# A change to a kernel

A Trainium2 kernel in Tile for eight cores. Each change is traced through the code before it is run; then its result is given, and at the end why.

## The inputs

From the reference program:

~~~python
D_MODEL = 1024
BATCH = 1
SEQ = 256
DEPTH = 1
D_FF = 2816
A_HEADS = 8
A_HEAD_DIM = 64
A_WIDTH = A_HEADS * A_HEAD_DIM
MOBA_BLOCK = 256
MOBA_TOPK = 3
Q_CHUNK = 64
G_GROUPS = 8
G_CHUNK = 128
G_WIDTH = 512
G_GROUP_DIM = G_WIDTH // G_GROUPS
IN_WIDTH = 3 * A_WIDTH + 2 * G_WIDTH
N_BRANCHES = 2
EPS = 1e-6
kernel_name = "hybrid_moba_gmlp_macaron_block"
_drawn_inputs = setup_float32
def setup_float32(seed: int = 0) -> dict:
    key = jax.random.key(0)
    ks = jax.random.split(key, 24)
    L, D = DEPTH, D_MODEL
    def w(k, shape, fan_in, mult=1.0):
        return jax.random.normal(k, shape, jnp.float32) * (mult * fan_in ** -0.5)
    def gain(k, shape):
        return 1.0 + 0.05 * jax.random.normal(k, shape, jnp.float32)
    def bias(k, shape, s=0.02):
        return s * jax.random.normal(k, shape, jnp.float32)
    return {
        "x": jax.random.normal(ks[0], (BATCH, SEQ, D), jnp.float32),
        "ffn1_norm": gain(ks[1], (L, D)),
        "ffn1_w_gate": w(ks[2], (L, D, D_FF), D),
        "ffn1_w_up": w(ks[3], (L, D, D_FF), D),
        "ffn1_w_down": w(ks[4], (L, D_FF, D), D_FF),
        "mix_norm": gain(ks[5], (L, D)),
        "w_in": w(ks[6], (L, D, IN_WIDTH), D),
        "gmlp_ln_g": gain(ks[7], (L, G_WIDTH)),
        "gmlp_ln_b": bias(ks[8], (L, G_WIDTH)),
        "gmlp_w_s": w(ks[9], (L, G_GROUPS, G_CHUNK, G_CHUNK), G_CHUNK, 0.5),
        "gmlp_b_s": 1.0 + bias(ks[10], (L, G_GROUPS, G_CHUNK), 0.05),
        "w_branch_attn": w(ks[11], (L, A_WIDTH, D), A_WIDTH),
        "w_branch_gmlp": w(ks[12], (L, G_WIDTH, D), G_WIDTH),
        "w_gate": w(ks[13], (L, D, N_BRANCHES * D), D),
        "b_gate": bias(ks[14], (L, N_BRANCHES * D)),
        "w_out": w(ks[15], (L, D, D), D),
        "ffn2_norm": gain(ks[16], (L, D)),
        "ffn2_w_gate": w(ks[17], (L, D, D_FF), D),
        "ffn2_w_up": w(ks[18], (L, D, D_FF), D),
        "ffn2_w_down": w(ks[19], (L, D_FF, D), D_FF),
        "final_norm": gain(ks[20], (D,)),
    }
def setup_float32(seed=0):
    import zlib
    import numpy as np
    out = dict(_drawn_inputs(seed))
    spreads = {}
    factors = {'gmlp_ln_g': 8.0,
     'gmlp_ln_b': 34.678,
     'gmlp_b_s': 3.592,
     'b_gate': 8.0,
     'ffn2_norm': 3.061}
    for name, (base, spread) in spreads.items():
        noise = np.random.default_rng([zlib.crc32(name.encode()), seed]).standard_normal(out[name].shape)
        drawn = base * np.exp(spread * noise) if base else spread * noise
        out[name] = __import__('jax').numpy.asarray(drawn.astype(out[name].dtype))
    for name, factor in factors.items():
        out[name] = (out[name] * factor).astype(out[name].dtype)
    return out
def setup_inputs():
    return {k: jnp.asarray(v).astype(jnp.bfloat16) for k, v in setup_float32(0).items()}
~~~

## The kernel

This version passes the check below.

~~~python
import ml_dtypes
import numpy as np
import concourse.bass as bass
from concourse import mybir
BF = mybir.dt.bfloat16
F32 = mybir.dt.float32
I32 = mybir.dt.int32
AF = mybir.ActivationFunctionType
OP = mybir.AluOpType
AX = mybir.AxisListType
ET = mybir.EngineType
C8 = ("core_a", "core_b", "hbm")
EPS = 1e-6
P = 128
CH = (128, 128, 96)
W = 4
def input_shard_spec():
    return {
        "ffn1_w_gate": (None, None, C8),
        "ffn1_w_up": (None, None, C8),
        "ffn1_w_down": (None, C8, None),
        "gmlp_ln_g": (None, C8),
        "gmlp_ln_b": (None, C8),
        "gmlp_w_s": (None, C8, None, None),
        "gmlp_b_s": (None, C8, None),
        "w_branch_attn": (None, None, C8),
        "w_branch_gmlp": (None, None, C8),
        "w_out": (None, None, C8),
        "ffn2_norm": (None, C8),
        "ffn2_w_gate": (None, None, C8),
        "ffn2_w_up": (None, None, C8),
        "ffn2_w_down": (None, None, C8),
        "final_norm": (C8,),
    }
def kernel(tc, ins, outs):
    nc = tc.nc
    G = [list(range(8))]
    eye_d = nc.inline_tensor(np.eye(P, dtype=np.float32).astype(ml_dtypes.bfloat16), name="cst_eye")
    with (
        tc.sbuf_pool(name="w", bufs=1) as wp,
        tc.sbuf_pool(name="s", bufs=1) as sp,
        tc.psum_pool(name="ps", bufs=8) as pp,
        tc.manual_schedule(engines={ET.PE, ET.Activation, ET.DVE, ET.SP, ET.Pool}),
    ):
        def bank(name, shape=(P, 512), dt=F32):
            return pp.tile(list(shape), dt, name=name, tag="b")
        def sb(name, shape, dt=BF):
            return sp.tile(shape, dt, name=name)
        def mm(out, lhsT, rhs, start, stop):
            nc.tensor.matmul(out, lhsT, rhs, start=start, stop=stop, skip_group_check=True)
        V, A, PL = nc.vector, nc.scalar, nc.gpsimd
        def after(ins_, on):
            tc.add_manual_dep(ins_.ins, on.ins.name,
                              mybir.DependencyInfo(mybir.DependencyClass.Sync, mybir.DependencyReason.DATA),
                              reason="load order")
        epsc = sb("epsc", [P, 1], F32)
        V.memset(epsc[:], EPS)
        mhalf = sb("mhalf", [P, 16], F32)
        V.memset(mhalf[:], -0.5)
        def rsqrt(out, v):
            PL.tensor_tensor(out, v, mhalf[:, 0:v.shape[1]], OP.pow)
        queued = []
        def ld(window=None, **kw):
            e = nc.sync.dma_start(**kw)
            if window is not None and len(queued) >= window:
                after(e, queued[-window])
            queued.append(e)
            return e
        LNEXP, SILU, GELU = "natural_log_exp_and_others", "silu_and_others", "gelu_apprx_tanh_and_others"
        x_in = ins["x"][0].rearrange("(a p) d -> p a d", p=P)
        x = sb("x", [P, 2, 1024])
        ones_1 = sb("ones_1", [P, P])
        V.memset(ones_1[:], 1.0)
        grow = sb("grow", [8, 128])
        PL.dma_start(out=grow[:], in_=ins["ffn1_norm"][0].rearrange("(k p) -> k p", p=P))
        ident_t = sb("ident", [P, P])
        ident = ident_t[:]
        PL.affine_select(ident, ones_1[:], [[-1, P]], OP.is_equal, 0.0, base=0, channel_multiplier=1)
        ld(out=x[:, :, 0:256], in_=x_in[:, :, 0:256])
        A.dma_start(out=x[:, :, 256:512], in_=x_in[:, :, 256:512])
        ld(out=x[:, :, 512:1024], in_=x_in[:, :, 512:1024])
        A.preload_act_table_set(SILU)
        wg1 = wp.tile([P, 8, 352], BF, name="wg1")
        wu1 = wp.tile([P, 8, 352], BF, name="wu1")
        for k, m in ((0, 1), (1, 2), (3, 2), (5, 3)):
            for t, n in ((wg1, "ffn1_w_gate"), (wu1, "ffn1_w_up")):
                ld(out=t[:, k:k + m, :], in_=ins[n][0, 128 * k:128 * k + 128 * m, :].rearrange("(k p) f -> p k f", p=P))
        wd1 = wp.tile([P, 3, 1024], BF, name="wd1")
        pid = nc.partition_id()
        own = sb("own", [P, 16])
        for c in range(3):
            if c == 2:
                ld(out=own[:], in_=eye_d[:, bass.ds(pid * 16, 16)])
            ld(out=wd1[0:CH[c], c, :], in_=ins["ffn1_w_down"][0, 128 * c:128 * c + CH[c], :])
        rows = sb("rows", [16, 128])
        V.memset(rows[:], 0.0)
        PL.dma_start(out=rows[0:8], in_=ins["mix_norm"][0].rearrange("(k p) -> k p", p=P))
        PL.dma_start(out=rows[8:9], in_=ins["ffn2_norm"][0:1, :])
        PL.dma_start(out=rows[9:11], in_=ins["b_gate"][0].rearrange("(j f) -> j f", j=2)[:, bass.ds(pid * 128, 128)])
        bsr = sb("bsr", [1, 128])
        PL.dma_start(out=bsr[:], in_=ins["gmlp_b_s"][0])
        frow_parts = [(64 * i, 64, ins["gmlp_ln_b"][0:1, :]) for i in range(2)]
        frow_parts.append((128, 128, ins["final_norm"].rearrange("(o f) -> o f", o=1)))
        frow_parts.append((256, 64, ins["gmlp_ln_g"][0:1, :]))
        ws = sb("ws", [P, P])
        ld(out=ws[:], in_=ins["gmlp_w_s"][0, 0])
        caus = sb("caus", [P, P])
        triu = sb("triu", [P, P])
        zeros = sb("zeros", [P, P])
        frow = sb("frow", [1, 320])
        lnb = sb("lnb", [P, P])
        gf = sb("gf", [P, P])
        win = wp.tile([P, 8, 5, 64], BF, name="win")
        def ld_in(j, src, k, n, window=None):
            return ld(window, out=win[:, k:k + n, j, :],
                      in_=ins["w_in"][0, 128 * k:128 * k + 128 * n].rearrange("(k p) (j f) -> p k j f", p=P, j=5)[:, :, src, bass.ds(pid * 64, 64)])
        for j, src in ((2, 4), (0, 2), (1, 3)):
            ld_in(j, src, 0, 8)
        for k in (0, 4):
            ld_in(3, 0, k, 4)
        wgt = wp.tile([P, 8, 2, 128], BF, name="wgt")
        def ld_gate(j, k, n):
            return ld(W + 2, out=wgt[:, k:k + n, j, :],
                      in_=ins["w_gate"][0, 128 * k:128 * k + 128 * n].rearrange("(k p) (j f) -> p k j f", p=P, j=2)[:, :, j, bass.ds(pid * 128, 128)])
        r1 = [[sb(f"r1{a}{h}", [P, 512]) for h in range(2)] for a in range(2)]
        nT = [sb(f"nT{a}", [P, 8, 16, 8]) for a in range(2)]
        rsA = sb("rsA", [P, 2, 8, 16], F32)
        h1o = sb("h1o", [P, 2, 8, 16], F32)
        stA = sb("stA", [P, 8, 2, 6], F32)
        cAa = sb("cAa", [64, 2, 8, 128])
        cAg = sb("cAg", [P, 2, 8, 128])
        mA = [sb(f"mA{a}", [P, 8, 128]) for a in range(2)]
        hA = [sb(f"hA{a}", [P, 8, 128]) for a in range(2)]
        sqA = [sb(f"sqA{a}", [P, 8], F32) for a in range(2)]
        HA = [[sb(f"HA{a}{c}", [P, 8, 128]) for c in range(3)] for a in range(2)]
        yA = [sb(f"yA{a}", [P, 8, 128]) for a in range(2)]
        ysA = [sb(f"ysA{a}", [P, 8], F32) for a in range(2)]
        shared = [*r1[0], *r1[1], *nT, rsA, h1o, stA, cAa, cAg, *mA, *hA, *sqA, *HA[0], *HA[1], *yA, *ysA]
        wz = sb("wz", [P, 512])
        V.memset(wz[:], 0.0)
        ones_b = sb("ones_b", [P, P])
        V.memset(ones_b[:], 1.0 / 1024)
        ones_f = sb("ones_f", [P, P], F32)
        V.memset(ones_f[:], 1.0)
        one_c = sb("one_c", [P, 1])
        V.memset(one_c[:], 1.0)
        one_r = sb("one_r", [1, P])
        V.memset(one_r[:], 1.0)
        eps8 = sb("eps8", [P, 1], F32)
        V.memset(eps8[:], EPS / 8)
        epsy = sb("epsy", [P, 8], F32)
        V.memset(epsy[:], EPS / 2)
        def warm(n, name, cols=512):
            b = bank(name)
            for _ in range(n):
                mm(b[:, 0:cols], wz[:, 0:128], wz[:, 0:cols], True, True)
        with tc.collective(replica_groups=G, shared_outs=[t[:] for t in shared], sems=32) as cc:
            sems = iter(cc.sems)
            def bcast(out, in_, acq, **kw):
                s = next(sems)
                inc = cc.remote_dma_broadcast_einops(out, in_, remote_sem=s, **kw)
                cc.wait_inc(s, inc, acquire=[acq])
            warm(4, "wm0")
            hT1 = sb("hT1", [P, 2, 3, 128])
            hid1 = sb("hid1", [P, 2, 352])
            sg1 = sb("sg1", [P, 2, 352])
            xT = sb("xT", [P, 8, 256])
            ss = sb("ss", [P, 2], F32)
            sh = sb("sh", [P, 3, 2], F32)
            junk = sb("junk", [P, 1024])
            junk2 = sb("junk2", [P, 1024])
            tp = [bank(f"tp{i}", (P, 1024), BF) for i in range(4)]
            tpk = [tp[k % 4][:, 256 * (k // 4):256 * (k // 4) + 256] for k in range(8)]
            gps = tp[0][:, 512:520]
            def ssq_x(i, lo, hi):
                V.scalar_tensor_tensor(junk2[:, lo:hi], x[:, 0, lo:hi], 1.0 / 1024, x[:, 0, lo:hi], OP.mult, OP.mult, accum_out=sh[:, i, 0:1])
                A.activation(junk[:, lo:hi], x[:, 1, lo:hi], AF.Square, scale=1.0 / 32, accum_out=sh[:, i, 1:2])
            g1 = sb("g1", [P, 8], F32)
            def xt(k):
                for a in range(2):
                    nc.tensor.transpose(tpk[k][:, 128 * a:128 * a + 128], x[:, a, 128 * k:128 * k + 128], ident)
            def xt_out(k):
                if k % 2 == 0:
                    V.tensor_scalar(xT[:, k, :], tpk[k], g1[:, k:k + 1], None, OP.mult)
                else:
                    A.activation(xT[:, k, :], tpk[k], AF.Copy, scale=g1[:, k:k + 1])
            gu = [[bank(f"gu{a}{j}", (P, 352)) for j in range(2)] for a in range(2)]
            def hid_mm(a, j, k):
                mm(gu[a][j][:], xT[:, k, 128 * a:128 * a + 128], (wg1, wu1)[j][:, k, :], k == 0, k == 7)
            ssq_x(0, 0, 256)
            xt(0)
            xt(1)
            nc.tensor.transpose(gps, grow[:], ident[0:8, 0:8])
            xt(2)
            xt(3)
            V.tensor_copy(g1[:], gps)
            for k in range(4):
                xt_out(k)
            ssq_x(1, 256, 512)
            for k in range(4, 8):
                xt(k)
            ssq_x(2, 512, 1024)
            xt_out(4)
            xt_out(5)
            V.tensor_tensor(ss[:], sh[:, 0], sh[:, 1], OP.add)
            V.scalar_tensor_tensor(ss[:], ss[:], EPS, sh[:, 2], OP.add, OP.add)
            rx = sb("rx", [P, 2], F32)
            rsqrt(rx[:], ss[:])
            xt_out(6)
            xt_out(7)
            cols = sb("cols", [P, 16], F32)
            hb = sb("hb", [P, 2], F32)
            g2h = sb("g2h", [P, 1], F32)
            idf = sb("idf", [P, P], F32)
            id2 = sb("id2", [P, P], F32)
            PL.tensor_copy(idf[:], ident)
            PL.tensor_scalar(id2[:], ident, 2.0, None, OP.mult)
            for k in range(5):
                for a in range(2):
                    for j in range(2):
                        hid_mm(a, j, k)
            rps = bank("rps", (P, 16), BF)
            nc.tensor.transpose(rps[:], rows[:], ident[0:16, 0:16])
            V.tensor_copy(cols[:], rps[:])
            V.tensor_scalar(hb[:], cols[:, 9:11], 0.5, None, OP.mult)
            V.tensor_scalar(g2h[:], cols[:, 8:9], 0.5, None, OP.mult)
            p1 = sb("p1", [P, 2, 1024])
            hp = {}
            sel = sb("sel", [P, 16])
            self_ = sb("self", [P, 16], F32)
            V.tensor_reduce(self_[:], ident.rearrange("p (r t) -> p t r", t=16), AX.X, OP.add)
            V.tensor_scalar(sel[:], self_[:], 0.5, None, OP.mult)
            for lo, n, src in frow_parts:
                PL.dma_start(out=frow[:, lo:lo + n], in_=src)
            PL.memset(zeros[:], 0.0)
            PL.affine_select(caus[:], zeros[:], [[-1, P]], OP.is_ge, -1e30, base=0, channel_multiplier=1)
            PL.affine_select(triu[:], ones_1[:], [[1, P]], OP.is_ge, 0.0, base=0, channel_multiplier=-1)
            def silu1(a):
                A.activation(sg1[:, a], gu[a][0][:], AF.Silu, scale=rx[:, a:a + 1])
            def swig(a):
                for lo, hi in ((0, 256), (256, 352)):
                    V.scalar_tensor_tensor(hid1[:, a, lo:hi], gu[a][1][:, lo:hi], rx[:, a:a + 1], sg1[:, a, lo:hi], OP.mult, OP.mult)
            def hid_t(a):
                hp[a, 0] = bank(f"hp{a}0", (P, 2, 128), BF)
                hp[a, 1] = bank(f"hp{a}1", (96, 128), BF)
                for c in range(2):
                    nc.tensor.transpose(hp[a, 0][:, c, :], hid1[:, a, 128 * c:128 * c + 128], ident)
                nc.tensor.transpose(hp[a, 1][:], hid1[:, a, 256:352], ident)
                V.tensor_copy(hT1[:, a, 0:2, :], hp[a, 0][:])
                if a:
                    A.copy(hT1[0:96, a, 2, :], hp[a, 1][:])
                else:
                    V.tensor_copy(hT1[0:96, a, 2, :], hp[a, 1][:])
            def down(a, h, i, on_act):
                d = bank(f"d{a}{h}{i}", (P, 256))
                col = 512 * h + 256 * i
                for c in range(3):
                    m = CH[c]
                    mm(d[:], hT1[0:m, a, c, :], wd1[0:m, c, col:col + 256], c == 0, c == 2)
                if on_act:
                    e = A.copy(p1[:, a, col:col + 256], d[:])
                else:
                    e = V.tensor_copy(p1[:, a, col:col + 256], d[:])
                if i:
                    bcast(r1[a][h][:], p1[:, a, 512 * h:512 * h + 512], r1[a][h][:], rearrange="R (S p) f -> S (R p) f")
                return e
            for a in range(2):
                for j in range(2):
                    for k in range(5, 8):
                        if (a, j, k) == (1, 1, 7):
                            silu1(0)
                            silu1(1)
                            A.preload_act_table_set(LNEXP)
                            swig(0)
                            hid_t(0)
                        hid_mm(a, j, k)
            swig(1)
            o = [[bank(f"o{a}{i}", (P, 8, 16)) for i in range(a + 1)] for a in range(2)]
            def residual(a):
                for i in range(a + 1):
                    for k in range(8):
                        mm(o[a][i][:, k, :], x[:, a, 128 * k:128 * k + 128], own[:], k == 0, False)
            residual(0)
            down(0, 0, 0, False)
            gates = [down(0, 0, 1, True)]
            hid_t(1)
            gates.append(down(0, 1, 0, False))
            down(0, 1, 1, True)
            gates.append(down(1, 0, 0, False))
            down(1, 0, 1, True)
            gates.append(down(1, 1, 0, False))
            down(1, 1, 1, True)
            after(ld_in(4, 1, 0, 4), gates[0])
            after(ld_in(4, 1, 4, 4), gates[1])
            after(ld_gate(0, 0, 2), gates[2])
            wsT = sb("wsT", [P, P])
            h1 = sb("h1", [P, 2, 8, 16], F32)
            n1 = sb("n1", [P, 2, 16, 8])
            sq1 = sb("sq1", [P, 2, 8, 16])
            def own_add(a, h):
                for ob in o[a]:
                    for k in range(4 * h, 4 * h + 4):
                        mm(ob[:, k, :], r1[a][h][:, 128 * (k % 4):128 * (k % 4) + 128], sel[:], False, True)
            def own_sum(a):
                own_add(a, 1)
                g = V.tensor_tensor(n1[:, a].rearrange("p t k -> p k t"), o[a][0][:],
                                    cols[:, 0:8].unsqueeze(2).to_broadcast([P, 8, 16]), OP.mult)
                bcast(nT[a][:].rearrange("p r t k -> p r (t k)"), n1[:, a].rearrange("p t k -> p (t k)"), nT[a][:],
                      repeat="R p f -> S p R f")
                A.activation(sq1[:, a], o[a][-1][:], AF.Square)
                return g
            msl = sb("msl", [P, 2, 16], F32)
            def own_norm(a):
                ms = bank(f"ms{a}", (P, 16))
                for k in range(8):
                    mm(ms[:], ones_b[:], sq1[:, a, k, :], k == 0, k == 7)
                rsb = sb(f"rsb{a}", [P, 16], F32)
                A.activation(msl[:, a], ms[:], AF.Ln, bias=epsc[:])
                A.activation(rsb[:], msl[:, a], AF.Exp, scale=-0.5)
                bcast(rsA[:, a], rsb[:], rsA[:, a], repeat="R p f -> S p R f")
            own_add(0, 0)
            gate_a = own_sum(0)
            after(ld_gate(0, 2, 2), gate_a)
            residual(1)
            wtp = bank("wtp", (P, P), BF)
            nc.tensor.transpose(wtp[:], ws[:], ident)
            V.tensor_tensor(wsT[:], wtp[:], triu[:], OP.mult)
            frp = bank("frp", (P, 320))
            mm(frp[:], one_r[:], frow[:], True, True)
            V.tensor_copy(lnb[:], frp[:, 0:128])
            V.tensor_copy(gf[:], frp[:, 128:256])
            lngB = sb("lngB", [P, 64])
            V.tensor_copy(lngB[:], frp[:, 256:320])
            own_add(1, 0)
            own_norm(0)
            V.tensor_copy(h1[:, 0], o[0][0][:])
            mx = bank("mx", (P, P))
            mm(mx[:], lnb[:], wsT[:], True, False)
            mm(mx[:], one_r[:], bsr[:], False, False)
            warm(1, "wmc", 256)
            gate_b = own_sum(1)
            after(ld_gate(0, 4, 2), gate_b)
            for j, k, n in ((0, 6, 2), (1, 0, 3), (1, 3, 3)):
                ld_gate(j, k, n)
            wg2 = wp.tile([P, 8, 352], BF, name="wg2")
            wu2 = wp.tile([P, 8, 352], BF, name="wu2")
            def ld_ffn2(lo, hi, gate=None):
                for i in range(lo, hi):
                    t, n = ((wg2, "ffn2_w_gate"), (wu2, "ffn2_w_up"))[i // 4]
                    k = i % 4 * 2
                    e = ld(W + 2 if gate is None else W, out=t[:, k:k + 2, :],
                           in_=ins[n][0, 128 * k:128 * k + 256, :].rearrange("(k p) f -> p k f", p=P))
                    if gate is not None and i == lo:
                        after(e, gate)
            def nTk(a, k):
                return nT[a][:].rearrange("p r t k -> p (r t) k")[:, :, k]
            vt = sb("vt", [P, 2, 64])
            uv = sb("uv", [P, 2, 128], F32)
            st = sb("st", [P, 2, 6], F32)
            qT = sb("qT", [64, 256])
            kT = sb("kT", [64, 256])
            nmx = sb("nmx", [P, 2], F32)
            rsum = sb("rsum", [P, 2], F32)
            pr = sb("pr", [P, 2, 256])
            prn = sb("prn", [P, 2, 256])
            prT = sb("prT", [P, 2, 2, 128])
            gr = sb("gr", [P, 2, 256], F32)
            tg = sb("tg", [P, 2, 256], F32)
            z1, qk = [None, None], [None, None]
            rc = sb("rc", [P, 2], F32)
            rsv = rsA[:].rearrange("p a r t -> p (a r t)")
            rcj = sb("rcj", [P, 2, 128], F32)
            def z_mm(a):
                z1[a] = bank(f"z1{a}", (P, 192))
                for k in range(8):
                    mm(z1[a][:, 64 * a:192], nTk(a, k), win[:, k, a:3, :], k == 0, k == 7)
            def v_mm():
                vp = bank("vp", (P, 64))
                for k in range(8):
                    mm(vp[:], nTk(1, k), win[:, k, 0, :], k == 0, k == 7)
                return vp
            def r_col(a):
                return V.scalar_tensor_tensor(rcj[:, a], rsv[:, 128 * a:128 * a + 128], 1.0, idf[:], OP.mult, OP.mult, accum_out=rc[:, a:a + 1])
            def gelu(a):
                for j in (1, 0):
                    A.activation(uv[:, a, 64 * j:64 * j + 64], z1[a][:, 64 * j + 64:64 * j + 128], AF.Gelu_apprx_tanh, scale=rc[:, a:a + 1])
            def v_scaled(a, src):
                V.tensor_scalar(vt[:, a, :], src, rc[:, a:a + 1], None, OP.mult)
            def stats(a):
                V.bn_stats(st[:, a, :], uv[:, a, 64:128])
            def qk_mm(a):
                qk[a] = bank(f"qk{a}", (P, 128))
                for k in range(8):
                    mm(qk[a][:], win[:, k, 3:5, :], nTk(a, k), k == 0, k == 7)
            def k_out(a):
                tok = slice(128 * a, 128 * a + 128)
                V.tensor_tensor(kT[:, tok], qk[a][64:128, :], rsv[64:128, tok], OP.mult)
            def q_out(a):
                tok = slice(128 * a, 128 * a + 128)
                return V.scalar_tensor_tensor(qT[:, tok], qk[a][0:64, :], 0.125, rsv[0:64, tok], OP.mult, OP.mult)
            gp = [bank(f"gp{j}", (P, 256)) for j in range(2)]
            def gate_mm(j, a, ks=range(8)):
                for k in ks:
                    mm(gp[j][:, 128 * a:128 * a + 128], wgt[:, k, j, :], nTk(a, k), k == 0 and a == 0, k == 7 and a == 1)
            s = [None, None]
            def mask(a):
                s[a] = bank(f"s{a}")
                mm(s[a][:, 128 * a:128 * a + 128], ident, caus[:], True, False)
            def scores(a):
                n = 128 * (a + 1)
                for b in range(a + 1):
                    mm(s[a][:, 128 * b:128 * b + 128], qT[:, 128 * a:n], kT[:, 128 * b:128 * b + 128], False, b == a)
            def smax(a):
                V.reduce_max(nmx[:, a:a + 1], s[a][:, 0:128 * (a + 1)], AX.X, negate=True)
            def probs(a):
                n = 128 * (a + 1)
                A.activation(pr[:, a, 0:n], s[a][:, 0:n], AF.Exp, bias=nmx[:, a:a + 1], accum_out=rsum[:, a:a + 1])
            mv = sb("mv", [P, 2, 2], F32)
            uT = sb("uT", [P, P], F32)
            utp = bank("utp", (P, P))
            cT = sb("cT", [P, P])
            catT = sb("catT", [P, P])
            vh = sb("vh", [P, 2, 64])
            vr = sb("vr", [P, 2], F32)
            vl = sb("vl", [P, 2], F32)
            rbs = sb("rbs", [P, P], F32)
            tmp = sb("tmp", [P, P], F32)
            ptp = [None, None]
            def transposed(a):
                ptp[a] = bank(f"ptp{a}", (P, 2, 128), BF)
                for b in range(a + 1):
                    nc.tensor.transpose(ptp[a][:, b, :], pr[:, a, 128 * b:128 * b + 128], ident)
            own_norm(1)
            V.tensor_copy(h1[:, 1], o[1][1][:])
            A.preload_act_table_set(GELU)
            for a in range(2):
                bcast(h1o[:, a], h1[:, a], h1o[:, a], rearrange="R p S t -> S p R t")
            r_col(0)
            z_mm(0)
            gelu(0)
            qk_mm(0)
            k_out(0)
            r_col(1)
            after(ld_gate(1, 6, 2), q_out(0))
            wb = wp.tile([P, 8, 128], BF, name="wb")
            for j, n in enumerate(("w_branch_attn", "w_branch_gmlp")):
                ld(W + 1, out=wb[64 * j:64 * j + 64], in_=ins[n][0].rearrange("(r p) f -> p r f", p=64))
            wo = wp.tile([P, 8, 128], BF, name="wo")
            for k in (0, 4):
                ld(W + 1, out=wo[:, k:k + 4, :], in_=ins["w_out"][0, 128 * k:128 * k + 512].rearrange("(k p) f -> p k f", p=P))
            z_mm(1)
            gelu(1)
            A.preload_act_table_set(LNEXP)
            qk_mm(1)
            stats(0)
            stats(1)
            bcast(stA[:], st[:], stA[:], repeat="R p a f -> S p R a f")
            k_out(1)
            q_out(1)
            mask(0)
            scores(0)
            mask(1)
            for a in range(2):
                mm(utp[64 * a:64 * a + 64], uv[:, a, 0:64], idf[:], True, True)
            smax(0)
            v_scaled(0, z1[0][:, 0:64])
            scores(1)
            probs(0)
            smax(1)
            vp1 = v_mm()
            probs(1)
            transposed(0)
            gate_mm(0, 0, range(6))
            transposed(1)
            rbp = bank("rbp", (P, P))
            def inv_mm(a):
                mm(rbp[64 * a:64 * a + 64], rsum[:, a:a + 1].to_broadcast([P, 64]), idf[:], True, True)
            vc = sb("vc", [P, 2, 64], F32)
            for a in range(2):
                V.bn_aggr(mv[:, a], stA[:, :, a, :])
            A.activation(vl[:], mv[:, :, 1], AF.Ln, bias=epsc[:])
            A.copy(prT[:, 0, 0:1, :], ptp[0][:, 0:1, :])
            A.activation(vr[:], vl[:], AF.Exp, scale=-0.5)
            A.copy(uT[:], utp[:])
            V.reciprocal(rsum[:, 0:1], rsum[:, 0:1])
            v_scaled(1, vp1[:])
            for a in range(2):
                V.scalar_tensor_tensor(vc[:, a], uv[:, a, 64:128], mv[:, a, 0:1], lngB[:], OP.subtract, OP.mult)
                if not a:
                    V.reciprocal(rsum[:, 1:2], rsum[:, 1:2])
            for a in range(2):
                inv_mm(a)
            gate_mm(0, 0, range(6, 8))
            V.tensor_copy(prT[:, 1], ptp[1][:])
            A.activation(vh[:, 1], vc[:, 1], AF.Copy, scale=vr[:, 1:2])
            V.tensor_scalar(vh[:, 0], vc[:, 0], vr[:, 0:1], None, OP.mult)
            A.copy(rbs[:], rbp[:])
            av = bank("av", (P, P))
            for a in range(2):
                for b in range(a + 1):
                    mm(av[64 * a:64 * a + 64], vt[:, b, :], prT[:, a, b, :], b == 0, b == a)
            for a in (1, 0):
                mm(mx[64 * a:64 * a + 64], vh[:, a], wsT[:], False, a == 0)
            V.tensor_tensor(catT[:], av[:], rbs[:], OP.mult)
            gate_c = V.tensor_tensor(cT[:], mx[:], uT[:], OP.mult)
            for a in range(2):
                bcast(cAa[:, a], catT[64 * a:64 * a + 64], cAa[:, a], repeat="R p f -> S p R f")
                bcast(cAg[64:128, a], cT[64 * a:64 * a + 64], cAg[64:128, a], repeat="R p f -> S p R f")
            gate_mm(0, 1)
            for a in range(2):
                gate_mm(1, a)
            A.preload_act_table_set(SILU)
            for j in range(2):
                V.tensor_tensor(gr[:, j, :], gp[j][:], rsv, OP.mult)
                A.activation(tg[:, j, :], gr[:, j, :], AF.Tanh, bias=hb[:, j:j + 1], scale=0.5)
            m1 = sb("m1", [P, 2, 128], F32)
            m2 = sb("m2", [P, 2, 128], F32)
            mT = sb("mT", [P, 2, 128])
            op = [bank(f"op{a}", (P, 128)) for a in range(2)]
            warm(1, "wm1")
            ld_ffn2(0, 3, gate_c)
            ya = [bank(f"ya{a}", (P, 128)) for a in range(2)]
            yg = [bank(f"yg{a}", (P, 128)) for a in range(2)]
            def branch(a, j, r):
                ps, src = ((ya, cAa), (yg, cAg))[j]
                mm(ps[a][:], wb[64 * j:64 * j + 64, r, :], src[64 * j:64 * j + 64, a, r, :], r == 0, r == 7)
            for a in range(2):
                for r in range(8):
                    for j in range(2):
                        branch(a, j, r)
            def gated(m, j, a, ps):
                V.scalar_tensor_tensor(m[:, a], tg[:, j, 128 * a:128 * a + 128], 1.0, ps[a][:], OP.add, OP.mult)
            gated(m1, 0, 0, ya)
            gated(m2, 1, 0, yg)
            gate_m = None
            for a in range(2):
                if a:
                    gated(m1, 0, 1, ya)
                    gated(m2, 1, 1, yg)
                gate_m = V.tensor_tensor(mT[:, a], m1[:, a], m2[:, a], OP.add)
                bcast(mA[a][:], mT[:, a], mA[a][:], repeat="R p f -> S p R f")
            ld_ffn2(3, 5, gate_m)
            for a in range(2):
                mm(op[a][:], id2[:], h1o[:, a].rearrange("p r t -> p (r t)"), True, False)
            warm(4, "wm2")
            h2 = sb("h2", [P, 2, 128], F32)
            h2g = sb("h2g", [P, 2, 128])
            sq2 = sb("sq2", [P, 2, 128])
            sqc = sb("sqc", [P, 2], F32)
            h2t = sb("h2t", [P, 2, 128], F32)
            sps = [None, None]
            h2tp = bank("h2tp", (P, 2, 128))
            for a in range(2):
                for r in range(8):
                    mm(op[a][:], wo[:, r, :], mA[a][:, r, :], False, r == 7)
            def send_h(a):
                e = V.tensor_scalar(h2g[:, a], op[a][:], g2h[:], None, OP.mult)
                bcast(hA[a][:], h2g[:, a], hA[a][:], repeat="R p f -> S p R f")
                return e
            def ssq_out(a):
                if a:
                    A.activation(h2[:, a], op[a][:], AF.Copy, scale=0.5)
                    mm(h2tp[:, 1], h2[:, 1], id2[:], True, True)
                e = A.activation(sq2[:, a], op[a][:], AF.Square, scale=1.0 / 64)
                sps[a] = bank(f"sps{a}", (P, 1))
                mm(sps[a][:], sq2[:, a], one_c[:], True, True)
                if not a:
                    A.activation(h2[:, a], op[a][:], AF.Copy, scale=0.5)
                A.activation(sqc[:, a:a + 1], sps[a][:], AF.Identity, bias=eps8[:, 0:1])
                return e
            hg0 = send_h(0)
            ssq_out(0)
            ld_ffn2(5, 8, hg0)
            bcast(sqA[0][:], sqc[:, 0:1], sqA[0][:], repeat="R p f -> S p (R f)")
            mm(h2tp[:, 0], h2[:, 0], id2[:], True, True)
            ssq_out(1)
            bcast(sqA[1][:], sqc[:, 1:2], sqA[1][:], repeat="R p f -> S p (R f)")
            wd2 = wp.tile([P, 8, 3, 128], BF, name="wd2")
            wd2_in = ins["ffn2_w_down"][0].rearrange("(r q) f -> q r f", r=8)
            for q in range(4):
                e = ld(W + 4, out=wd2[:, 2 * q:2 * q + 2, 0:2, :],
                   in_=wd2_in[0:256, 2 * q:2 * q + 2].rearrange("(p c) r f -> p r c f", c=2))
            r2b = sb("r2b", [P, 2, 128], F32)
            r2y = sb("r2y", [P, 2], F32)
            r2s = sb("r2s", [P, 2], F32)
            def r2_out(a):
                V.tensor_reduce(r2s[:, a:a + 1], sqA[a][:], AX.X, OP.add)
                rsqrt(r2y[:, a:a + 1], r2s[:, a:a + 1])
            r2f = r2y
            hid2 = sb("hid2", [P, 2, 352])
            sg2 = sb("sg2", [P, 2, 352])
            hT2 = sb("hT2", [P, 2, 3, 128])
            y = [None, None]
            gg = {}
            def hcols(c):
                return slice(c, 256, 2) if c < 2 else slice(256, 352)
            def gate2(a, send=None):
                b = bank(f"gg{a}", (P, 352))
                for k in range(8):
                    if send and k == 4:
                        send2(*send)
                    mm(b[:], hA[a][:, k, :], wg2[:, k, :], k == 0, k == 7)
                gg[a] = b
            def up2(a, c, send=None):
                m = CH[c]
                b = bank(f"gu{a}{c}_2", (P, m))
                for k in range(8):
                    if send and k == 2:
                        send2(*send)
                    mm(b[:], hA[a][:, k, :], wu2[:, k, hcols(c)], k == 0, k == 7)
                return V.tensor_tensor(hid2[:, a, hcols(c)], b[:], sg2[:, a, hcols(c)], OP.mult)
            def send2(a, c):
                m = CH[c]
                b = bank(f"ht{a}{c}", (m, 128), BF)
                nc.tensor.transpose(b[:], hid2[:, a, hcols(c)], ident)
                V.tensor_copy(hT2[0:m, a, c], b[:])
                bcast(HA[a][c][0:m], hT2[0:m, a, c], HA[a][c][0:m], repeat="R p f -> S p R f")
            def y_mm(a, c):
                if c == 0:
                    y[a] = bank(f"y{a}", (P, 128))
                m = CH[c]
                for r in range(8):
                    mm(y[a][:], HA[a][c][0:m, r, :], wd2[0:m, r, c, :], c == 0 and r == 0, c == 2 and r == 7)
            ysq = sb("ysq", [P, 2], F32)
            yf = sb("yf", [P, 2, 128], F32)
            yg_ = sb("yg_", [P, 2, 128])
            def y_out(a):
                V.scalar_tensor_tensor(yf[:, a], y[a][:], r2f[:, a:a + 1], h2t[:, a], OP.mult, OP.add)
                A.activation(junk[:, 0:128], yf[:, a], AF.Square, scale=1.0 / 32, accum_out=ysq[:, a:a + 1])
                V.tensor_tensor(yg_[:, a], yf[:, a], gf[:], OP.mult)
                bcast(ysA[a][:], ysq[:, a:a + 1], ysA[a][:], repeat="R p f -> S p (R f)")
                bcast(yA[a][:], yg_[:, a], yA[a][:], repeat="R p f -> S p R f")
            r2_out(0)
            send_h(1)
            gate2(0)
            gate_y = A.activation(sg2[:, 0], gg[0][:], AF.Silu, scale=r2f[:, 0:1])
            A.copy(h2t[:], h2tp[:])
            r2_out(1)
            up2(0, 0)
            up2(0, 1)
            up2(0, 2, (0, 0))
            for q in range(2):
                l = ld(W + 4, out=wd2[0:96, 4 * q:4 * q + 4, 2, :], in_=wd2_in[256:352, 4 * q:4 * q + 4])
                after(l, gate_y)
            send2(0, 1)
            gate2(1, (0, 2))
            A.activation(sg2[:, 1], gg[1][:], AF.Silu, scale=r2f[:, 1:2])
            up2(1, 0)
            up2(1, 1)
            up2(1, 2, (1, 0))
            send2(1, 1)
            y_mm(0, 0)
            send2(1, 2)
            y_mm(0, 1)
            y_mm(0, 2)
            y_out(0)
            yt = sb("yt", [P, 2], F32)
            ytj = sb("ytj", [P, 2, 8], F32)
            yr = sb("yr", [P, 2], F32)
            def final_scale(a):
                V.scalar_tensor_tensor(ytj[:, a], ysA[a][:], 1.0, epsy[:], OP.mult, OP.add, accum_out=yt[:, a:a + 1])
                rsqrt(yr[:, a:a + 1], yt[:, a:a + 1])
            ot = sb("ot", [P, 2, 1024])
            ov = outs[0][0].rearrange("(a p) d -> p a d", p=P)
            def out_piece(a, h, on_act):
                yv = yA[a][:].rearrange("p r f -> p (r f)")
                col = slice(512 * h, 512 * h + 512)
                if on_act:
                    A.activation(ot[:, a, col], yv[:, col], AF.Copy, scale=yr[:, a:a + 1])
                else:
                    V.tensor_scalar(ot[:, a, col], yv[:, col], yr[:, a:a + 1], None, OP.mult)
                (A if on_act else nc.sync).dma_start(out=ov[:, a, col], in_=ot[:, a, col])
            for c in range(3):
                y_mm(1, c)
            final_scale(0)
            y_out(1)
            out_piece(0, 0, False)
            out_piece(0, 1, False)
            final_scale(1)
            out_piece(1, 0, False)
            out_piece(1, 1, True)
~~~

## The check

Each version is built for the chip and then run in the instruction-level simulator with its race detector on. The run must end, and the outputs must be finite and agree with the reference within bounds. A version can fail by a data race, a semaphore race, a deadlock, NaN or inf, wrong values, a read of memory that it has not written, or a refusal by the build. The simulator fills memory that was never written with NaN and refuses most reads of bytes that still belong to an earlier tile. Tile gives a tile its slot at its first write; tiles of one tag take their slots in the order in which the code first writes them, while other ready work may be reordered; a deadlock over slots is found when the kernel is built.

## Change 1, to the kernel above

~~~diff
--- before.py
+++ after.py
@@ -281,8 +281,8 @@
                     for k in range(8):
                         mm(o[a][i][:, k, :], x[:, a, 128 * k:128 * k + 128], own[:], k == 0, False)
             residual(0)
-            down(0, 0, 0, False)
-            gates = [down(0, 0, 1, True)]
+            gates = [down(0, 0, 0, False)]
+            gates.append(down(0, 0, 1, True))
             hid_t(1)
             gates.append(down(0, 1, 0, False))
             down(0, 1, 1, True)
@@ -290,9 +290,11 @@
             down(1, 0, 1, True)
             gates.append(down(1, 1, 0, False))
             down(1, 1, 1, True)
-            after(ld_in(4, 1, 0, 4), gates[0])
+            ld_in(4, 1, 0, 2)
+            after(ld_in(4, 1, 2, 2), gates[0])
             after(ld_in(4, 1, 4, 4), gates[1])
             after(ld_gate(0, 0, 2), gates[2])
+            after(ld_gate(0, 2, 2), gates[3])
             wsT = sb("wsT", [P, P])
             h1 = sb("h1", [P, 2, 8, 16], F32)
             n1 = sb("n1", [P, 2, 16, 8])
@@ -320,7 +322,7 @@
                 bcast(rsA[:, a], rsb[:], rsA[:, a], repeat="R p f -> S p R f")
             own_add(0, 0)
             gate_a = own_sum(0)
-            after(ld_gate(0, 2, 2), gate_a)
+            after(ld_gate(0, 4, 2), gate_a)
             residual(1)
             wtp = bank("wtp", (P, P), BF)
             nc.tensor.transpose(wtp[:], ws[:], ident)
@@ -334,13 +336,13 @@
             own_add(1, 0)
             own_norm(0)
             V.tensor_copy(h1[:, 0], o[0][0][:])
+            gate_b = own_sum(1)
             mx = bank("mx", (P, P))
             mm(mx[:], lnb[:], wsT[:], True, False)
             mm(mx[:], one_r[:], bsr[:], False, False)
             warm(1, "wmc", 256)
-            gate_b = own_sum(1)
-            after(ld_gate(0, 4, 2), gate_b)
-            for j, k, n in ((0, 6, 2), (1, 0, 3), (1, 3, 3)):
+            after(ld_gate(0, 6, 2), gate_b)
+            for j, k, n in ((1, 0, 3), (1, 3, 3)):
                 ld_gate(j, k, n)
             wg2 = wp.tile([P, 8, 352], BF, name="wg2")
             wu2 = wp.tile([P, 8, 352], BF, name="wu2")
@@ -513,31 +515,24 @@
             for j in range(2):
                 V.tensor_tensor(gr[:, j, :], gp[j][:], rsv, OP.mult)
                 A.activation(tg[:, j, :], gr[:, j, :], AF.Tanh, bias=hb[:, j:j + 1], scale=0.5)
-            m1 = sb("m1", [P, 2, 128], F32)
-            m2 = sb("m2", [P, 2, 128], F32)
+            m1 = sb("m1", [P, 2, 2, 128], F32)
             mT = sb("mT", [P, 2, 128])
             op = [bank(f"op{a}", (P, 128)) for a in range(2)]
-            warm(1, "wm1")
             ld_ffn2(0, 3, gate_c)
-            ya = [bank(f"ya{a}", (P, 128)) for a in range(2)]
-            yg = [bank(f"yg{a}", (P, 128)) for a in range(2)]
+            ya = [bank(f"ya{a}", (P, 2, 128)) for a in range(2)]
             def branch(a, j, r):
-                ps, src = ((ya, cAa), (yg, cAg))[j]
-                mm(ps[a][:], wb[64 * j:64 * j + 64, r, :], src[64 * j:64 * j + 64, a, r, :], r == 0, r == 7)
-            for a in range(2):
+                src = (cAa, cAg)[j]
+                mm(ya[a][:, j], wb[64 * j:64 * j + 64, r, :], src[64 * j:64 * j + 64, a, r, :], r == 0 and j == 0, r == 7 and j == 1)
+            for a in range(2):
+                branch(a, 0, 0)
                 for r in range(8):
-                    for j in range(2):
-                        branch(a, j, r)
-            def gated(m, j, a, ps):
-                V.scalar_tensor_tensor(m[:, a], tg[:, j, 128 * a:128 * a + 128], 1.0, ps[a][:], OP.add, OP.mult)
-            gated(m1, 0, 0, ya)
-            gated(m2, 1, 0, yg)
+                    if r:
+                        branch(a, 0, r)
+                    branch(a, 1, r)
             gate_m = None
             for a in range(2):
-                if a:
-                    gated(m1, 0, 1, ya)
-                    gated(m2, 1, 1, yg)
-                gate_m = V.tensor_tensor(mT[:, a], m1[:, a], m2[:, a], OP.add)
+                V.scalar_tensor_tensor(m1[:, a], tg[:, :, 128 * a:128 * a + 128], 1.0, ya[a][:], OP.add, OP.mult)
+                gate_m = V.tensor_tensor(mT[:, a], m1[:, a, 0], m1[:, a, 1], OP.add)
                 bcast(mA[a][:], mT[:, a], mA[a][:], repeat="R p f -> S p R f")
             ld_ffn2(3, 5, gate_m)
             for a in range(2):
@@ -554,25 +549,21 @@
                 for r in range(8):
                     mm(op[a][:], wo[:, r, :], mA[a][:, r, :], False, r == 7)
             def send_h(a):
-                e = V.tensor_scalar(h2g[:, a], op[a][:], g2h[:], None, OP.mult)
+                e = A.activation(h2g[:, a], op[a][:], AF.Copy, scale=g2h[:])
                 bcast(hA[a][:], h2g[:, a], hA[a][:], repeat="R p f -> S p R f")
                 return e
             def ssq_out(a):
-                if a:
-                    A.activation(h2[:, a], op[a][:], AF.Copy, scale=0.5)
-                    mm(h2tp[:, 1], h2[:, 1], id2[:], True, True)
                 e = A.activation(sq2[:, a], op[a][:], AF.Square, scale=1.0 / 64)
+                V.tensor_scalar(h2[:, a], op[a][:], 0.5, None, OP.mult)
                 sps[a] = bank(f"sps{a}", (P, 1))
                 mm(sps[a][:], sq2[:, a], one_c[:], True, True)
-                if not a:
-                    A.activation(h2[:, a], op[a][:], AF.Copy, scale=0.5)
+                mm(h2tp[:, a], h2[:, a], id2[:], True, True)
                 A.activation(sqc[:, a:a + 1], sps[a][:], AF.Identity, bias=eps8[:, 0:1])
                 return e
             hg0 = send_h(0)
             ssq_out(0)
             ld_ffn2(5, 8, hg0)
             bcast(sqA[0][:], sqc[:, 0:1], sqA[0][:], repeat="R p f -> S p (R f)")
-            mm(h2tp[:, 0], h2[:, 0], id2[:], True, True)
             ssq_out(1)
             bcast(sqA[1][:], sqc[:, 1:2], sqA[1][:], repeat="R p f -> S p (R f)")
             wd2 = wp.tile([P, 8, 3, 128], BF, name="wd2")
~~~

### Trace

1. The hunks in order.
 - Hunk 1: `gates` now begins with `down(0, 0, 0, False)`, so the list has five entries instead of four.
 - Hunk 2: the `ld_in(4, 1, 0, 4)` load splits into k 0..1 (ungated) and k 2..3 (gated on `gates[0]`). `ld_gate(0, 2, 2)` moves up, gated on `gates[3]`. Buffers: `win`, `wgt`.
 - Hunk 3: the load after `gate_a` becomes `ld_gate(0, 4, 2)`.
 - Hunk 4: `own_sum(1)` moves ahead of `mx` and `wmc` (PSUM tag "b"). `ld_gate(0, 6, 2)` takes the `gate_b` gate and leaves the loop.
 - Hunk 5: `m1`/`m2` merge into `m1 [P,2,2,128]`. `wm1` is dropped. `ya` and `yg` (four banks) merge into two tiles `ya[a] [P,2,128]`. `branch` flags change, and `gated` becomes one DVE instruction per a.
 - Hunk 6: `send_h` moves from DVE to ScalarE. In `ssq_out`, `h2` is written by DVE, and the `h2tp` matmul for both a moves inside.

2. Do the loads still cover each weight once? For `win` j=4: k 0..1, 2..3, 4..7. For `wgt` j=0: (0,2), (2,2), (4,2), (6,2). For j=1: (0,3), (3,3), and `after(ld_gate(1, 6, 2), q_out(0))` for 6..7. Every k is written once, so `wgt[:, k, j, :]` and `win[:, k, 3:5, :]` have a writer before their readers.

3. Are the gate indices right? `gates` holds d000, d001, d010, d100, d110 in that order. `gates[3]` is the DVE copy of `down(1, 0, 0, False)`, which exists. It depends on PE work and on `wd1`, which is loaded earlier on SP. No gate depends on a load queued behind it. `gate_a` needs r1 broadcasts from earlier copies, and `gate_b` needs `own_add(1, 1)`, also upstream. `ld_gate` uses window 6 and looks back to an already queued load. No cycle.

4. Does moving `own_sum(1)` reorder slots? It allocates no bank: it writes o[1][0] and o[1][1], opened in `residual(1)`. First writes keep the order wtp, frp, ms0, mx, wmc. `mx` and the warm matmul merely wait on PE behind `own_add(1, 1)`, whose input is `r1[1][1]`, broadcast earlier. That add does not need `mx`. Closed by `mm(mx[:], lnb[:], wsT[:], True, False)`, still the first write of `mx`.

5. The merged `ya` tile: does accumulation survive two groups in one bank? The tile is 2×128×4 = 1024 bytes, one bank. For a=0 the order is (j0,r0) with start, (j1,r0) without, (j0,r1), (j1,r1), ..., (j0,r7), (j1,r7) with stop. The start clears the written bits over the whole bank. (j1,r0) lands on columns 128..255 with bits clear and overwrites; later trips add. The Trainium skill's PSUM page gives exactly this idiom: first_mm only on the first matmul issued there, with disjoint columns. The values on paper are right. For a=1 the other bank does the same.

6. Which array rows do these matmuls use? The operands are `wb[64 * j:64 * j + 64, r, :]` and `src[64 * j:64 * j + 64, a, r, :]`. For j=0 both start at partition 0 with K=64, giving row tile 0..63. For j=1 both start at partition 64, giving row tile 64..127. The output `ya[a][:, j]` covers all 128 partitions, so both use all four quadrants.
 Before, j=0 wrote `ya[a]` and j=1 wrote `yg[a]`, two PSUM tiles and hence two banks. Now they write columns 0..127 and 128..255 of one bank.

7. Does anything order (j0,r) against (j1,r)? Trip r=0: `branch(a, 0, 0)` and then `branch(a, 1, 0)`, adjacent on PE, from disjoint row groups. Middle trip r=4: (0,4), (1,4), adjacent again, and (1,4) is followed by (0,5). Last trip r=7: (0,7), (1,7). Every adjacent pair alternates row tiles.
 The Trainium skill's TensorE page states that matmuls on distinct row groups run concurrently, starting about 4 ns apart; each streams 128 columns, over 50 ns. In-order starts and ends therefore leave them overlapping. The PSUM page states that different row tiles cannot access one bank at the same time, that software must synchronise them, and that two such writes into one bank × quadrant raise PSUM_COLLISION at four or more fp32 columns. Here there are 128 columns.

8. Could the framework insert a wait? Both instructions are on PE, and between two TensorE instructions the automatic dependency gives queue order only, explicitly not enough across row tiles. Disjoint columns do not help, since the conflict is by bank × quadrant. The hoisted `branch(a, 0, 0)` puts no wait between it and `branch(a, 1, 0)`; the issue order is the same as a plain loop. The suspicion stays open and becomes a finding: an unordered PSUM bank conflict.

9. Does the rest of the kernel already mix row tiles in one bank? `mx` takes K=1 at row 0 and K=128 at row 0. `s[a]` takes K=128 (ident) and K=64 at row 0 (qT). `d` and `y` take K=128 and K=96 from row 0. `gps` shares `tp[0]` with K=8 from row 0. All these overlap in array rows, beginning at row 0, so none is a pair of disjoint row tiles. The `ya` pair is new in kind.

10. The merged DVE gate: `tg[:, :, 128 * a:128 * a + 128]` is [P,2,128] fp32 in SBUF, `ya[a][:]` is [P,2,128] in PSUM, and the output `m1[:, a]` is [P,2,128]. There is one PSUM input and the shapes agree. The sum reads `m1[:, a, 0]` and `m1[:, a, 1]`, both just written. No leftover `m2`; the remaining `yg_` is another tile.

11. `send_h` on ScalarE: `A.activation(h2g[:, a], op[a][:], AF.Copy, scale=g2h[:])` uses a [P,1] fp32 SBUF scale and a PSUM input, both legal. `hg0` is an ACT instruction and serves as a gate like `gate_y`. ACT Square and the DVE copy both read `op[a]`; same-bank accesses of two engines are serialized within a tensor.

12. `h2tp`: the first writes remain wm2, sps0, h2tp, sps1. The second `h2tp` start clears bits but not `h2tp[:, 0]` data, which is a finished single matmul. Both halves are written before `A.copy(h2t[:], h2tp[:])`. Fewer tag "b" tiles are live than before, and readers of the older ones precede. No deadlock appears.

13. Weighing: loads, gates, slots, shapes and accumulation bits all close. What remains is the interleaved pair of row tiles 0..63 and 64..127 writing one bank in `branch`, on every r, with no ordering beyond the queue. Values would be right if the writes were serialized, so a pass hinges only on the checker not modelling row-tile concurrency. The forecast is a PSUM bank conflict reported as a race, first met at `branch(0, 1, 0)` against `branch(0, 0, 0)`.

Verdict before the run: it fails with a data race (chance of passing: 23 in 100).

### Result

The version failed with a data race.

~~~text
concourse.bass_interp.WorkerRaceCondition: Worker process crashed during simulation: 3 (exit code 1), 8 (exit code 1)
Worker 3 raised bass_rust.PsumBankConflict: PSUM bank conflict (core 2): PE WRITE(ya0_709) and the earlier PE WRITE(ya0_709) both use PSUM bank 4, partitions 0-31, and nothing orders them: the earlier instruction is PE instruction #482 and engine PE is only synchronized with PE instructions through #432. PSUM collision: two Tensor Engine matmuls from different row tiles (stationary operands at SBUF partitions 0 and 64, tiling mode 64x128) write the same PSUM bank quadrant (partitions 0-127 and 0-127) without ordering. The PE array runs different row tiles of one tiling mode concurrently; on tr [cut]
Prior Instruction I-711 :  PE Matmult wait:S[DMAHOSTGEN0_88]>=64 out=[dt.float32@ya0_709_set:[[256, 128], [1, 128]]] in=[dt.bfloat16@cAa_174_set:[[2048, 64], [1, 128]], dt.bfloat16@wb_569_set:[[1024, 64], [1, 128]]] start_tensor_calc=True stop_tensor_calc=False tile_size=(64, 128) tile_position=(0, 0) ldweights=False  layer=timed_kernel
Current Instruction I-712 :  PE Matmult wait:S[DMAHOSTGEN1_88]>=64 out=[dt.float32@ya0_709_set+128:[[256, 128], [1, 128]]] in=[dt.bfloat16@cAg_175_set+131072:[[2048, 64], [1, 128]], dt.bfloat16@wb_569_set+65536:[[1024, 64], [1, 128]]] start_tensor_calc=False stop_tensor_calc=False tile_size=(64, 128) tile_position=(64, 0) ldweights=False  layer=timed_kernel
Prior Instruction Traceback:
File "kernel.py", line 527, in kernel
branch(a, 0, 0)
File "kernel.py", line 525, in branch
mm(ya[a][:, j], wb[64 * j:64 * j + 64, r, :], src[64 * j:64 * j + 64, a, r, :], r == 0 and j == 0, r == 7 and j == 1)
File "kernel.py", line 50, in mm
nc.tensor.matmul(out, lhsT, rhs, start=start, stop=stop, skip_group_check=True)
~~~

## Trying a fix

Steps 6 to 8 found it: I-711 and I-712 are `branch(0, 0, 0)` and `branch(0, 1, 0)`, row tiles at partitions 0 and 64, both in bank 4 through `ya0_709`. Only the merged `ya` does this. A repair must give each row tile its own PSUM tile.

~~~diff
--- before.py
+++ after.py
@@ -520,8 +520,8 @@
             op = [bank(f"op{a}", (P, 128)) for a in range(2)]
             ld_ffn2(0, 3, gate_c)
-            ya = [bank(f"ya{a}", (P, 2, 128)) for a in range(2)]
+            ya = [[bank(f"ya{a}{j}", (P, 128)) for j in range(2)] for a in range(2)]
             def branch(a, j, r):
                 src = (cAa, cAg)[j]
-                mm(ya[a][:, j], wb[64 * j:64 * j + 64, r, :], src[64 * j:64 * j + 64, a, r, :], r == 0 and j == 0, r == 7 and j == 1)
+                mm(ya[a][j][:], wb[64 * j:64 * j + 64, r, :], src[64 * j:64 * j + 64, a, r, :], r == 0, r == 7)
             for a in range(2):
                 branch(a, 0, 0)
@@ -532,5 +532,6 @@
             gate_m = None
             for a in range(2):
-                V.scalar_tensor_tensor(m1[:, a], tg[:, :, 128 * a:128 * a + 128], 1.0, ya[a][:], OP.add, OP.mult)
+                for j in range(2):
+                    V.scalar_tensor_tensor(m1[:, a, j], tg[:, j, 128 * a:128 * a + 128], 1.0, ya[a][j][:], OP.add, OP.mult)
                 gate_m = V.tensor_tensor(mT[:, a], m1[:, a, 0], m1[:, a, 1], OP.add)
                 bcast(mA[a][:], mT[:, a], mA[a][:], repeat="R p f -> S p R f")
~~~

Each `ya[a][j]` is written by one row tile only, so adjacent matmuls hit different banks, and each group has its own start and stop. First writes run through four `ya` tiles, `op0`, `op1`, `wm2` and `sps0`: eight slots, and the `ya` readers precede `h2tp`, so no slot deadlock is expected. The unmerged DVE reads stay within one bank. The remaining risk is the `send_h` and `ssq_out` part, which the stopped run may not have reached. Chance of passing: 90 in 100.

The patched version passed the check.

The pass confirms that with `ya[a][j]` in separate tiles the conflict is gone; the patched version was not run on a chip. The patch cures the fault. It gives up the shared bank and the single gate instruction per a, but keeps the merged `m1`. "A repair must give each row tile its own PSUM tile" is too strong: ordering the two writes would also do. No other printed pair needs mending.

## Why change 1 failed

The deciding rule is on the Trainium skill's PSUM page: different row tiles may not write one bank at the same time, and software must order them. Before the change `ya[a]` and `yg[a]` were separate tiles; two live tiles never share a bank. A chip would be harmed by overlapping writes: that page measured error 1004 at four or more fp32 columns, and here there are 128. This kernel itself was not run on a chip.

The trace in hindsight. The forecast was right. Steps 6 to 8 decided it, and they hold. Step 1 is wrong on one point of hunk 6: only the `h2tp` matmul for a=0 moves into `ssq_out`; the one for a=1 was already there. The verdict does not rest on it. Step 13 left open whether the checker models row-tile concurrency; the message settles that it does.

The doubts in steps 2 to 4, 11 and 12 concern edits that the patched version keeps, namely the regrouped loads, the moved `own_sum(1)`, the ScalarE `send_h` and the new `ssq_out`; its pass clears them together for the simulator, none of them alone. The merged `m1` and its sum in step 10 pass too. The three-dimensional gate instruction of that step is split by the repair, so no passing run covers it.

To carry over. When matmul outputs are merged into one PSUM tile, check the start partitions of their SBUF operands: if matmuls with only PE queue order between them come from different row tiles of one tiling mode, disjoint columns do not make one bank quadrant safe, so give each row tile its own PSUM tile or order the writes.
